# Retention layer, then windowed grouped-query attention over shared keys and values

A Trainium2 kernel in Tile, and a series of changes to it. Each change is traced through the code, then its result is given.

The setup block builds a relative-position bias table in DRAM; phase_a then applies retention to blocks of 512 rows and writes the residual stream to the `xmid` tiles, and phase_b reads them for windowed attention with sinks and writes `out`. Every projection splits its operands into float32r high and low parts and accumulates three TensorE products into four `pp` banks, while transposes, scores and state updates use four `rr` banks. Python generators interleave the projections of the next unit with the retention or attention of the present one through `drive`. Order on the chip comes from the dependencies between tiles: a tile takes a slot of its tag at its first write, and when every slot is taken a later tile of that tag waits until all accessors of an earlier one are done. All live SBUF pools share one partition budget; the Trainium skill's page "SBUF — State Buffer" gives 224 KiB active, less 16 KiB of DMA-descriptor scratch, which leaves 208 KiB.

## The inputs

The reference program's inputs, by name, type and shape:

~~~text
x: float32 [1, 2048, 1024]
a_norm_g: float32 [1, 1024]
a_w_in: float32 [1, 1024, 6144]
a_w_out: float32 [1, 2048, 1024]
kv_norm_g: float32 [1024]
w_kv: float32 [1024, 256]
k_norm_g: float32 [64]
rel_bias: float32 [32, 16]
b_norm_g: float32 [1, 1024]
b_w_in: float32 [1, 1024, 2048]
b_q_norm_g: float32 [1, 64]
b_sinks: float32 [1, 16]
b_w_out: float32 [1, 1024, 1024]
~~~

## The kernel

This version passes the check below.

~~~python
import math
from contextlib import ExitStack
import numpy as np
import concourse.bass as bass
import concourse.tile as tile
from concourse import mybir
from concourse.masks import make_identity
from concourse._compat import with_exitstack
F32 = mybir.dt.float32
F32R = mybir.dt.float32r
BF16 = mybir.dt.bfloat16
AF = mybir.ActivationFunctionType
ALU = mybir.AluOpType
AX = mybir.AxisListType
P = 128
D = 1024
KT = D // P
T = 512
MT = T // P
RH = 4
DK = 256
DV = 512
HD = 64
QH = 16
KVH = 2
GQ = QH // KVH
EPS = 1e-6
NBUCK = 32
WINDOW = 128
def drive(main, side, ratio):
    main_on = side_on = True
    while main_on or side_on:
        for _ in range(ratio):
            if main_on:
                main_on = next(main, "end") != "end"
        if side_on:
            side_on = next(side, "end") != "end"
@with_exitstack
def tile_yoco(ctx, tc, x, w_a, wo_a, w_kv, w_b, wo_b, ag, kvg, bg, kng, qng,
              relb, sinks, cos_t, sin_t, mask_t, vdec, epsd, onehot, out):
    nc = tc.nc
    S = x.shape[0]
    NG = S // T
    gamC = [float((1.0 - 2.0 ** (-5.0 - h)) ** 128) for h in range(RH)]
    dram = ctx.enter_context(tc.tile_pool(name="dram", bufs=1, space=bass.MemoryType.DRAM))
    const = ctx.enter_context(tc.tile_pool(name="const", bufs=1))
    xtp = ctx.enter_context(tc.tile_pool(name="xtp", bufs=1))
    wp = ctx.enter_context(tc.tile_pool(name="wp", bufs=3))
    x1p = ctx.enter_context(tc.tile_pool(name="x1p", bufs=MT))
    small = ctx.enter_context(tc.tile_pool(name="small", bufs=4))
    pp = ctx.enter_context(tc.tile_pool(name="pp", bufs=4, space=bass.MemoryType.PSUM))
    rr = ctx.enter_context(tc.tile_pool(name="rr", bufs=4, space=bass.MemoryType.PSUM))
    xmid = [dram.tile([P, D], F32, name=f"xmid{i}") for i in range(S // P)]
    ident = const.tile([P, P], F32, name="ident")
    make_identity(nc, ident)
    ident_r = const.tile([P, P], F32R, name="ident_r")
    nc.vector.tensor_copy(ident_r, ident)
    neghalf = const.tile([P, GQ], F32, name="neghalf")
    nc.vector.memset(neghalf, -0.5)
    def bank(name):
        return rr.tile([P, 512], F32, tag="rr", name=name)
    def rsqrt_mean(ss, n, width, name, eps=EPS):
        r = small.tile([P, width], F32, tag=f"r{width}", name=f"r_{name}")
        nc.gpsimd.tensor_scalar(r, ss, 1.0 / n, eps, op0=ALU.mult, op1=ALU.add)
        nc.gpsimd.tensor_tensor(r, r, neghalf[:, :width], op=ALU.pow)
        return r
    def wload(src, cols, name, kscale=None):
        kn = 1024 // cols
        raw = wp.tile([P, kn, cols], F32, tag="raw", name=f"raw_{name}")
        nc.sync.dma_start(raw, src)
        hi = wp.tile([P, kn, cols], F32R, tag="whi", name=f"whi_{name}")
        lo = wp.tile([P, kn, cols], F32R, tag="wlo", name=f"wlo_{name}")
        if kscale is None:
            nc.scalar.copy(hi, raw)
            nc.vector.tensor_tensor(lo, raw, hi.bitcast(F32), op=ALU.subtract)
        else:
            for k in range(kn):
                nc.scalar.mul(hi[:, k, :], raw[:, k, :], kscale[:, k : k + 1])
                nc.vector.scalar_tensor_tensor(
                    lo[:, k, :], raw[:, k, :], kscale[:, k : k + 1], hi[:, k, :].bitcast(F32),
                    op0=ALU.mult, op1=ALU.subtract)
        return hi, lo
    def proj(src, nk, xhi, xlo, feat, evac, name, kscale=None, cols=512):
        kn = 1024 // cols
        bk = [pp.tile([P, 512], F32, tag="pp", name=f"pp_{name}_{m}") for m in range(4)]
        for kp in range(nk // kn):
            hi, lo = wload(src[kp], cols, f"{name}_{kp}",
                           None if kscale is None else kscale[:, kp * kn : (kp + 1) * kn])
            for kk in range(kn):
                k = kp * kn + kk
                st, sp = k == 0, k == nk - 1
                for m in range(4):
                    sl = slice(m * P, (m + 1) * P)
                    o = bk[m][:, :cols]
                    if feat:
                        nc.tensor.matmul(o, hi[:, kk, sl], xhi[:, k, :], start=st, stop=False)
                        nc.tensor.matmul(o, hi[:, kk, sl], xlo[:, k, :], start=False, stop=False)
                        nc.tensor.matmul(o, lo[:, kk, sl], xhi[:, k, :], start=False, stop=sp)
                    else:
                        nc.tensor.matmul(o, xhi[:, k, sl], hi[:, kk, :], start=st, stop=False)
                        nc.tensor.matmul(o, xhi[:, k, sl], lo[:, kk, :], start=False, stop=False)
                        nc.tensor.matmul(o, xlo[:, k, sl], hi[:, kk, :], start=False, stop=sp)
            yield
        for m in range(4):
            evac(m, bk[m])
        yield
    def prep(rows, g, gb, name):
        xhi = xtp.tile([P, KT, T], F32R, tag="xhi", name=f"xhi_{name}")
        xlo = xtp.tile([P, KT, T], F32R, tag="xlo", name=f"xlo_{name}")
        for m in range(MT):
            xin = wp.tile([P, D], F32, tag="raw", name=f"xin_{name}_{m}")
            nc.sync.dma_start(xin, rows(m))
            junk = small.tile([P, D], BF16, tag="junk", bufs=1, name=f"jx_{name}_{m}")
            ss = small.tile([P, 1], F32, tag="ss1", name=f"ssx_{name}_{m}")
            nc.scalar.activation(junk, xin, AF.Square, accum_out=ss)
            r = rsqrt_mean(ss, D, 1, f"x_{name}_{m}")
            if gb is None:
                nc.vector.tensor_scalar_mul(xin, xin, r)
            else:
                nc.vector.scalar_tensor_tensor(xin, xin, r, gb, op0=ALU.mult, op1=ALU.mult)
            sl = slice(m * P, (m + 1) * P)
            for half in range(2):
                tp = bank(f"xt_{name}_{m}_{half}")
                for k in range(4):
                    kk = half * 4 + k
                    nc.tensor.transpose(tp[:, k * P : (k + 1) * P],
                                        xin[:, kk * P : (kk + 1) * P], ident)
                t3 = tp.rearrange("p (k t) -> p k t", k=4)
                ks = slice(half * 4, half * 4 + 4)
                nc.scalar.copy(xhi[:, ks, sl], t3)
                nc.vector.tensor_tensor(xlo[:, ks, sl], t3, xhi[:, ks, sl].bitcast(F32),
                                        op=ALU.subtract)
            yield
        return xhi, xlo
    def out_proj(src, ohi, olo, x1, dst, name):
        for half in range(2):
            hs = slice(half * 512, (half + 1) * 512)
            def evac(m, ps):
                nc.vector.tensor_tensor(x1[m][:, hs], x1[m][:, hs], ps, op=ALU.add)
                if dst is not None and half == 1:
                    nc.sync.dma_start(dst(m), x1[m])
            yield from proj(src[half], 4, ohi, olo, False, evac, f"{name}_{half}")
    def load_x1(rows, name):
        x1 = []
        for m in range(MT):
            t = x1p.tile([P, D], F32, tag="x1", name=f"x1_{name}_{m}")
            nc.sync.dma_start(t, rows(m))
            x1.append(t)
        return x1
    def phase_a(pa):
        cst = pa["const"]
        p1, p2, vp, gp = pa["p1"], pa["p2"], pa["v"], pa["g"]
        agb = cst.tile([P, D], F32, name="agb")
        nc.sync.dma_start(agb, ag.partition_broadcast(P))
        mask = cst.tile([P, P], F32, name="mask")
        nc.sync.dma_start(mask, mask_t)
        vd = cst.tile([P, RH], F32, name="vd")
        nc.sync.dma_start(vd, vdec)
        ep = cst.tile([P, RH], F32, name="ep")
        nc.sync.dma_start(ep, epsd)
        S32 = [cst.tile([P, 2, DV], F32, name=f"S{h}") for h in range(RH)]
        units = [(g, h) for g in range(NG) for h in range(RH)]
        nu = len(units)
        st = {}
        def main(u):
            g, h = units[u]
            n = f"a{u}"
            if h == 0:
                xt = yield from prep(lambda m: x[(g * MT + m) * P : (g * MT + m + 1) * P, :],
                                     g, agb, n)
                cs = p1.tile([P, T], F32, tag="cos", name=f"cos_{n}")
                sn = p1.tile([P, T], F32, tag="sin", name=f"sin_{n}")
                nc.sync.dma_start(cs, cos_t[:, g * T : (g + 1) * T])
                nc.sync.dma_start(sn, sin_t[:, g * T : (g + 1) * T])
                st["g"] = (xt, cs, sn)
            (xhi, xlo), cs, sn = st["g"]
            q = p2.tile([P, 2, T], F32, tag="q", name=f"q_{n}")
            k = p2.tile([P, 2, T], F32, tag="k", name=f"k_{n}")
            held = []
            def evac_qk(m, ps):
                held.append(ps)
                if m % 2:
                    dst = (q, k)[m // 2]
                    p_1, p_2 = held[m - 1], held[m]
                    t = [p2.tile([P, T], F32, tag="th", name=f"th_{n}_{m}_{i}") for i in range(2)]
                    nc.vector.tensor_tensor(dst[:, 0, :], p_1, cs, op=ALU.mult)
                    nc.vector.tensor_tensor(t[1], p_1, sn, op=ALU.mult)
                    nc.vector.tensor_tensor(t[0], p_2, sn, op=ALU.mult)
                    nc.vector.tensor_tensor(dst[:, 1, :], p_2, cs, op=ALU.mult)
                    nc.vector.tensor_tensor(dst[:, 0, :], dst[:, 0, :], t[0], op=ALU.subtract)
                    nc.vector.tensor_tensor(dst[:, 1, :], dst[:, 1, :], t[1], op=ALU.add)
            yield from proj(w_a[h, 0], KT, xhi, xlo, True, evac_qk, f"{n}qk")
            vhi, vlo, gate = [], [], []
            def evac_v(m, ps):
                a = vp.tile([P, DV], F32R, tag="vhi", name=f"vhi_{n}_{m}")
                b = vp.tile([P, DV], F32R, tag="vlo", name=f"vlo_{n}_{m}")
                nc.scalar.mul(a, ps, vd[:, h : h + 1])
                nc.vector.scalar_tensor_tensor(b, ps, vd[:, h : h + 1], a.bitcast(F32),
                                               op0=ALU.mult, op1=ALU.subtract)
                vhi.append(a)
                vlo.append(b)
            yield from proj(w_a[h, 1], KT, xhi, xlo, False, evac_v, f"{n}v")
            def evac_g(m, ps):
                a = gp.tile([P, DV], F32, tag="gate", name=f"gate_{n}_{m}")
                nc.scalar.activation(a, ps, AF.Silu)
                gate.append(a)
            yield from proj(w_a[h, 2], KT, xhi, xlo, False, evac_g, f"{n}g")
            st[u] = (q, k, vhi, vlo, gate)
        def ret(u):
            g, h = units[u]
            n = f"r{u}"
            q, k, vhi, vlo, gate = st.pop(u)
            if h == 0:
                st["x1"] = load_x1(lambda m: x[(g * MT + m) * P : (g * MT + m + 1) * P, :], n)
            ohi = p1.tile([P, 4, T], F32R, tag="ohi", name=f"ohi_{n}")
            olo = p1.tile([P, 4, T], F32R, tag="olo", name=f"olo_{n}")
            sp = bank(f"sc_{n}")
            for c in range(MT):
                sl = slice(c * P, (c + 1) * P)
                for d in range(2):
                    nc.tensor.matmul(sp[:, sl], k[:, d, sl], q[:, d, sl], start=d == 0, stop=d == 1)
            s = p1.tile([P, MT, P], F32, tag="s", name=f"s_{n}")
            nc.vector.tensor_tensor(s, sp.rearrange("p (c i) -> p c i", c=MT),
                                    mask.unsqueeze(1).to_broadcast([P, MT, P]), op=ALU.mult)
            shi = p1.tile([P, MT, P], F32R, tag="shi", name=f"shi_{n}")
            slo = p1.tile([P, MT, P], F32R, tag="slo", name=f"slo_{n}")
            nc.scalar.copy(shi, s)
            nc.vector.tensor_tensor(slo, s, shi.bitcast(F32), op=ALU.subtract)
            qhi = p1.tile([P, 2, T], F32R, tag="qhi", name=f"qhi_{n}")
            qlo = p1.tile([P, 2, T], F32R, tag="qlo", name=f"qlo_{n}")
            nc.scalar.copy(qhi, q)
            nc.vector.tensor_tensor(qlo, q, qhi.bitcast(F32), op=ALU.subtract)
            for c in range(MT):
                C = g * MT + c
                first, last = C == 0, C == NG * MT - 1
                sl = slice(c * P, (c + 1) * P)
                if c % 2 == 0 and not (C + 1 == NG * MT - 1 and False):
                    kp = bank(f"kt_{n}_{c}")
                    for cc in range(2):
                        for d in range(2):
                            nc.tensor.transpose(
                                kp[:, cc * DK + d * P : cc * DK + (d + 1) * P],
                                k[:, d, (c + cc) * P : (c + cc + 1) * P], ident)
                    khi = p2.tile([P, 2, DK], F32R, tag="khi", name=f"khi_{n}_{c}")
                    klo = p2.tile([P, 2, DK], F32R, tag="klo", name=f"klo_{n}_{c}")
                    k3 = kp.rearrange("p (c d) -> p c d", c=2)
                    nc.scalar.mul(khi, k3, gamC[h])
                    nc.vector.scalar_tensor_tensor(klo, k3, gamC[h], khi.bitcast(F32),
                                                   op0=ALU.mult, op1=ALU.subtract)
                dl = []
                if not last:
                    for d in range(2):
                        ps = bank(f"dl_{n}_{c}_{d}")
                        ds_ = slice(d * P, (d + 1) * P)
                        kh, kl = khi[:, c % 2, ds_], klo[:, c % 2, ds_]
                        nc.tensor.matmul(ps, kh, vhi[c], start=True, stop=False)
                        nc.tensor.matmul(ps, kh, vlo[c], start=False, stop=False)
                        nc.tensor.matmul(ps, kl, vhi[c], start=False, stop=True)
                        dl.append(ps)
                op = bank(f"o_{n}_{c}")
                if not first:
                    Shi, Slo = st["S", h]
                    for d in range(2):
                        nc.tensor.matmul(op, qhi[:, d, sl], Shi[:, d, :], start=d == 0, stop=False)
                        nc.tensor.matmul(op, qhi[:, d, sl], Slo[:, d, :], start=False, stop=False)
                        nc.tensor.matmul(op, qlo[:, d, sl], Shi[:, d, :], start=False, stop=False)
                nc.tensor.matmul(op, shi[:, c, :], vhi[c], start=first, stop=False)
                nc.tensor.matmul(op, shi[:, c, :], vlo[c], start=False, stop=False)
                nc.tensor.matmul(op, slo[:, c, :], vhi[c], start=False, stop=True)
                if not last:
                    for d in range(2):
                        if first:
                            nc.vector.tensor_copy(S32[h][:, d, :], dl[d])
                        else:
                            nc.vector.scalar_tensor_tensor(S32[h][:, d, :], S32[h][:, d, :],
                                                           gamC[h], dl[d], op0=ALU.mult, op1=ALU.add)
                    if c < MT - 1:
                        split_state(h, f"{n}_{c}")
                junk = small.tile([P, D], BF16, tag="junk", bufs=1, name=f"jo_{n}_{c}")
                ss = small.tile([P, 1], F32, tag="ss1", name=f"sso_{n}_{c}")
                nc.scalar.activation(junk[:, :DV], op, AF.Square, accum_out=ss)
                r = rsqrt_mean(ss, DV, 1, f"o_{n}_{c}", eps=ep[:, h : h + 1])
                og = gate[c]
                nc.vector.scalar_tensor_tensor(og, op, r, og, op0=ALU.mult, op1=ALU.mult)
                tp = bank(f"ot_{n}_{c}")
                for e in range(4):
                    nc.tensor.transpose(tp[:, e * P : (e + 1) * P], og[:, e * P : (e + 1) * P], ident)
                t3 = tp.rearrange("p (k t) -> p k t", k=4)
                nc.scalar.copy(ohi[:, :, sl], t3)
                nc.vector.tensor_tensor(olo[:, :, sl], t3, ohi[:, :, sl].bitcast(F32), op=ALU.subtract)
                yield
            if u + 1 < nu and (units[u + 1][0] > 0):
                split_state(units[u + 1][1], n)
            dst = None
            if h == RH - 1:
                dst = lambda m: xmid[g * MT + m]
            yield from out_proj(wo_a[h], ohi, olo, st["x1"], dst, f"ao{u}")
        def split_state(h, n):
            a = p1.tile([P, 2, DV], F32R, tag="Shi", name=f"Shi_{n}")
            b = p1.tile([P, 2, DV], F32R, tag="Slo", name=f"Slo_{n}")
            nc.scalar.copy(a, S32[h])
            nc.vector.tensor_tensor(b, S32[h], a.bitcast(F32), op=ALU.subtract)
            st["S", h] = (a, b)
        for _ in main(0):
            pass
        for u in range(nu):
            drive(main(u + 1) if u + 1 < nu else iter(()), ret(u), 2)
    def phase_b(pb):
        cst = pb["const"]
        p1, p2 = pb["p1"], pb["p2"]
        kvgs = cst.tile([P, KT], F32, name="kvgs")
        nc.sync.dma_start(kvgs, kvg)
        bgs = cst.tile([P, KT], F32, name="bgs")
        nc.sync.dma_start(bgs, bg)
        gq = cst.tile([P, HD], F32, name="gq")
        gk = cst.tile([P, HD], F32, name="gk")
        nc.sync.dma_start(gq, qng.partition_broadcast(P))
        nc.sync.dma_start(gk, kng.partition_broadcast(P))
        nc.vector.scalar_tensor_tensor(gk, gk, HD ** -0.5, gq, op0=ALU.mult, op1=ALU.mult)
        snk = cst.tile([P, QH], F32, name="snk")
        nc.sync.dma_start(snk, sinks.partition_broadcast(P))
        bias = cst.tile([P, QH, 2 * P], F32, name="bias")
        nc.sync.dma_start(bias, bass.AP(tensor=bdr.tensor, offset=bdr.offset + P - 1,
                                        ap=[[383, P], [P * 384, QH], [1, 2 * P]]))
        units = [(g, kv) for g in range(NG) for kv in range(KVH)]
        nu = len(units)
        st = {}
        def main(u):
            g, kv = units[u]
            n = f"b{u}"
            if kv == 0:
                st["xt"] = yield from prep(lambda m: xmid[g * MT + m], g, None, n)
                xhi, xlo = st["xt"]
                kst = p2.tile([P, KVH * 2, MT, P], F32R, tag="kst", name=f"kst_{n}")
                vst = p2.tile([P, MT, KVH * HD], F32, tag="vst", name=f"vst_{n}")
                st["kv", g] = (kst, vst)
                def evac_kv(m, ps):
                    sq = p1.tile([P, 512], F32, tag="sq", name=f"sqk_{n}_{m}")
                    nc.scalar.activation(sq[:, : KVH * HD], ps[:, : KVH * HD], AF.Square)
                    ss = small.tile([P, GQ], F32, tag="ss8", name=f"ssk_{n}_{m}")
                    nc.vector.tensor_reduce(ss[:, :KVH], sq[:, : KVH * HD].rearrange("p (h d) -> p h d", d=HD),
                                            axis=AX.X, op=ALU.add)
                    r = rsqrt_mean(ss[:, :KVH], HD, KVH, f"k_{n}_{m}")
                    kn = p1.tile([P, GQ, HD], F32, tag="qn", name=f"kn_{n}_{m}")[:, :KVH, :]
                    for v_ in range(KVH):
                        nc.vector.scalar_tensor_tensor(kn[:, v_, :], ps[:, v_ * HD : (v_ + 1) * HD],
                                                       r[:, v_ : v_ + 1], gk, op0=ALU.mult, op1=ALU.mult)
                    nc.scalar.copy(vst[:, m, :], ps[:, KVH * HD : 2 * KVH * HD])
                    kd = p1.tile([P, GQ, 2 * HD], F32R, tag="qs", name=f"kd_{n}_{m}")[:, : 2 * KVH, :].rearrange(
                        "p (a b) d -> p a b d", b=2)
                    nc.scalar.copy(kd[:, :, 0, 0:HD], kn)
                    nc.vector.tensor_tensor(kd[:, :, 1, 0:HD], kn, kd[:, :, 0, 0:HD].bitcast(F32),
                                            op=ALU.subtract)
                    nc.vector.tensor_copy(kd[:, :, :, HD : 2 * HD], kd[:, :, :, 0:HD].bitcast(F32))
                    tp = bank(f"ktp_{n}_{m}")
                    tr = tp.bitcast(F32R)
                    for j in range(4):
                        nc.tensor.transpose(tr[:, j * P : (j + 1) * P], kd[:, j // 2, j % 2, :], ident_r)
                    nc.vector.tensor_copy(kst[:, :, m, :], tp.rearrange("p (a t) -> p a t", a=4))
                yield from proj(w_kv, KT, xhi, xlo, False, evac_kv, f"{n}kv", kscale=kvgs, cols=256)
            xhi, xlo = st["xt"]
            qst = []
            def evac_q(m, ps):
                sq = p1.tile([P, 512], F32, tag="sq", name=f"sq_{n}_{m}")
                nc.scalar.activation(sq, ps, AF.Square)
                ss = small.tile([P, GQ], F32, tag="ss8", name=f"ssq_{n}_{m}")
                nc.vector.tensor_reduce(ss, sq.rearrange("p (h d) -> p h d", d=HD), axis=AX.X, op=ALU.add)
                r = rsqrt_mean(ss, HD, GQ, f"q_{n}_{m}")
                qn = p1.tile([P, GQ, HD], F32, tag="qn", name=f"qn_{n}_{m}")
                nc.vector.tensor_tensor(qn, ps.rearrange("p (h d) -> p h d", d=HD),
                                        r.unsqueeze(2).to_broadcast([P, GQ, HD]), op=ALU.mult)
                qs = p1.tile([P, GQ, 2 * HD], F32R, tag="qs", name=f"qs_{n}_{m}")
                nc.scalar.copy(qs[:, :, 0:HD], qn)
                nc.vector.tensor_tensor(qs[:, :, HD : 2 * HD], qn, qs[:, :, 0:HD].bitcast(F32),
                                        op=ALU.subtract)
                qT = p1.tile([P, GQ, P], F32R, tag="qst", bufs=7, name=f"qst_{n}_{m}")
                qst.append(qT)
                for half in range(2):
                    tp = bank(f"qtp_{n}_{m}_{half}")
                    tr = tp.bitcast(F32R)
                    for j in range(4):
                        nc.tensor.transpose(tr[:, j * P : (j + 1) * P], qs[:, half * 4 + j, :], ident_r)
                    dst = qT[:, half * 4 : half * 4 + 4, :]
                    t3 = tp.rearrange("p (a t) -> p a t", a=4)
                    if half:
                        nc.vector.tensor_copy(dst, t3)
                    else:
                        nc.scalar.copy(dst, t3)
            yield from proj(w_b[kv, 0], KT, xhi, xlo, False, evac_q, f"{n}q", kscale=bgs)
            st[u] = (qst, st["kv", g], st.get(("kv", g - 1)))
        def gates(u):
            n = f"b{u}"
            kv = units[u][1]
            xhi, xlo = st["xt"]
            gate = p1.tile([P, 4, T], F32, tag="gate", name=f"gate_{n}")
            st["gate", u] = gate
            def evac_g(m, ps):
                nc.scalar.activation(gate[:, m, :], ps, AF.Silu)
            yield from proj(w_b[kv, 1], KT, xhi, xlo, True, evac_g, f"{n}g", kscale=bgs)
        def attn(u):
            g, kv = units[u]
            n = f"t{u}"
            qst, cur, prev = st.pop(u)
            gate = st.pop(("gate", u))
            if kv == 0:
                st["x1"] = load_x1(lambda m: xmid[g * MT + m], n)
            ohi = p1.tile([P, 4, T], F32R, tag="ohi", name=f"ohi_{n}")
            olo = p1.tile([P, 4, T], F32R, tag="olo", name=f"olo_{n}")
            for m in range(MT):
                sl = slice(m * P, (m + 1) * P)
                b0 = 1 if g * MT + m == 0 else 0
                nb = 2 - b0
                w = nb * P
                if m:
                    runs = [(cur, m - 1, 2, 0)]
                elif b0:
                    runs = [(cur, 0, 1, 0)]
                else:
                    runs = [(prev, MT - 1, 1, 0), (cur, 0, 1, P)]
                mx = small.tile([P, GQ], F32, tag="mx", name=f"mx_{n}_{m}")
                nm = small.tile([P, GQ], F32, tag="nm", name=f"nm_{n}_{m}")
                es = small.tile([P, GQ], F32, tag="es", name=f"es_{n}_{m}")
                den = small.tile([P, GQ], F32, tag="den", name=f"den_{n}_{m}")
                snv = snk[:, kv * GQ : (kv + 1) * GQ]
                pT = {}
                for par in range(2):
                    pt = p1.tile([P, 4, 2 * P], F32, tag="P", bufs=2, name=f"P_{n}_{m}_{par}")
                    hs = slice(4 * par, 4 * par + 4)
                    for j in range(4):
                        h = 2 * j + par
                        if j % 2 == 0:
                            sp = bank(f"s_{n}_{m}_{h}")
                        o = sp[:, (j % 2) * 256 : (j % 2) * 256 + w]
                        for (kt, _), kb, kn, c0 in runs:
                            for hl in range(2):
                                nc.tensor.matmul(o[:, c0 : c0 + kn * P], qst[m][:, h, :],
                                                 kt[:, kv * 2 + hl, kb : kb + kn, :],
                                                 start=hl == 0, stop=hl == 1)
                        nc.vector.tensor_tensor_reduce(
                            out=pt[:, j, :w], in0=o, in1=bias[:, kv * GQ + h, b0 * P :],
                            scale=1.0, scalar=snv[:, h : h + 1],
                            op0=ALU.add, op1=ALU.max, accum_out=mx[:, 4 * par + j : 4 * par + j + 1])
                    nc.vector.tensor_scalar_mul(nm[:, hs], mx[:, hs], -1.0)
                    for j in range(4):
                        c = 4 * par + j
                        nc.scalar.activation(pt[:, j, :w], pt[:, j, :w], AF.Exp,
                                             bias=nm[:, c : c + 1], accum_out=den[:, c : c + 1])
                    sn = snv.rearrange("p (j t) -> p t j", t=2)[:, par, :]
                    nc.vector.tensor_tensor(es[:, hs], sn, mx[:, hs], op=ALU.subtract)
                    nc.scalar.activation(es[:, hs], es[:, hs], AF.Exp)
                    nc.vector.tensor_tensor(den[:, hs], den[:, hs], es[:, hs], op=ALU.add)
                    nc.vector.reciprocal(den[:, hs], den[:, hs])
                    for j in range(4):
                        c = 4 * par + j
                        nc.vector.tensor_scalar_mul(pt[:, j, :w], pt[:, j, :w], den[:, c : c + 1])
                    for b in range(nb):
                        tp = bank(f"pT_{n}_{m}_{b}_{par}")
                        for j in range(4):
                            nc.tensor.transpose(tp[:, j * P : (j + 1) * P],
                                                pt[:, j, b * P : (b + 1) * P], ident)
                        t = p2.tile([P, 512], F32, tag=f"pT{par}", name=f"pTs_{n}_{m}_{b}_{par}")
                        if b:
                            nc.vector.tensor_copy(t, tp)
                        else:
                            nc.scalar.copy(t, tp)
                        pT[b, par] = t
                    yield
                op = bank(f"o_{n}_{m}")
                for b in range(nb):
                    blk = m - 1 + b0 + b
                    vv = (cur if blk >= 0 else prev)[1][:, blk % MT, kv * HD : (kv + 1) * HD]
                    for par in range(2):
                        nc.tensor.matmul(op[par * HD : (par + 1) * HD, :], vv, pT[b, par],
                                         start=b == 0, stop=b == nb - 1)
                og = p1.tile([P, 4, P], F32, tag="og", name=f"og_{n}_{m}")
                nc.vector.tensor_tensor(og, op.rearrange("p (a t) -> p a t", a=4), gate[:, :, sl],
                                        op=ALU.mult)
                nc.scalar.copy(ohi[:, :, sl], og)
                nc.vector.tensor_tensor(olo[:, :, sl], og, ohi[:, :, sl].bitcast(F32), op=ALU.subtract)
                yield
            if u + 1 < nu:
                while next(st["main"], "end") != "end":
                    pass
                yield from gates(u + 1)
            dst = None
            if kv == KVH - 1:
                dst = lambda m: out[(g * MT + m) * P : (g * MT + m + 1) * P, :]
            yield from out_proj(wo_b[kv], ohi, olo, st["x1"], dst, f"bo{u}")
        for _ in main(0):
            pass
        for _ in gates(0):
            pass
        for u in range(nu):
            st["main"] = main(u + 1) if u + 1 < nu else iter(())
            drive(st["main"], attn(u), 1)
    with tc.tile_pool(name="setup", bufs=1) as sp_:
        oh = sp_.tile([NBUCK + 1, 384], F32, name="oh")
        nc.scalar.dma_start(oh, onehot)
        rb = sp_.tile([NBUCK + 1, QH], F32, name="rb")
        nc.vector.memset(rb, 1.0)
        nc.scalar.dma_start(rb[:NBUCK, :], relb)
        bp = bank("biasp")
        nc.tensor.matmul(bp[:QH, :384], rb, oh, start=True, stop=True)
        bsb = sp_.tile([QH, 384], F32, name="bsb")
        nc.vector.tensor_copy(bsb, bp[:QH, :384])
        bdr = dram.tile([QH, P, 384], F32, name="bdr")
        nc.scalar.dma_start(bdr, bsb.unsqueeze(1).to_broadcast([QH, P, 384]))
    with ExitStack() as es:
        mk = lambda name, bufs: es.enter_context(tc.tile_pool(name=name, bufs=bufs))
        phase_a(dict(const=mk("ca", 1), p1=mk("a1", 1), p2=mk("a2", 2), v=mk("av", 5), g=mk("ag", 4)))
    with ExitStack() as es:
        mk = lambda name, bufs: es.enter_context(tc.tile_pool(name=name, bufs=bufs))
        phase_b(dict(const=mk("cb", 1), p1=mk("b1", 1), p2=mk("b2", 2)))
def _xpos(seq):
    f = np.float32
    lin = np.arange(128, dtype=f) * (f(1) / f(127))
    lin[-1] = 1
    angle = (f(1) / np.power(10000.0, lin.astype(float)).astype(f)).astype(f)
    ph = (np.arange(seq, dtype=f)[:, None] * angle).astype(f).astype(float)
    return (np.ascontiguousarray(np.cos(ph).T.astype(f)), np.ascontiguousarray(np.sin(ph).T.astype(f)))
def _onehot():
    f = np.float32
    oh = np.zeros((NBUCK + 1, 384), f)
    for xx in range(384):
        dist = 255 - xx
        if not 0 <= dist < WINDOW:
            oh[NBUCK, xx] = -1e30
            continue
        me = NBUCK // 2
        if dist < me:
            b = dist
        else:
            v = np.log(f(dist) / f(me)) / f(math.log(128 / me)) * f(NBUCK - me)
            b = min(me + int(v), NBUCK - 1)
        oh[b, xx] = 1.0
    return oh
def _tiles(w):
    k, c = w.shape
    kn = 1024 // c
    return w.reshape(k // (kn * 128), kn, 128, c).transpose(0, 2, 1, 3)
def _layout(inputs):
    g = {k: np.asarray(v) for k, v in inputs.items()}
    seq = g["x"].shape[1]
    w = g["a_w_in"][0]
    a = []
    for h in range(RH):
        cols = []
        for base in (h * DK, D + h * DK):
            cols += [np.arange(base, base + DK, 2), np.arange(base + 1, base + DK, 2)]
        a.append([_tiles(w[:, np.concatenate(cols)]),
                  _tiles(w[:, 2 * D + h * DV : 2 * D + (h + 1) * DV]),
                  _tiles(w[:, 4 * D + h * DV : 4 * D + (h + 1) * DV])])
    wo = g["a_w_out"][0]
    bw, bo = g["b_w_in"][0], g["b_w_out"][0]
    h_ = np.arange(RH)
    gam = 1.0 - 2.0 ** (-5.0 - h_)
    idx = np.arange(128)[:, None] + 1.0
    cos, sin = _xpos(seq)
    arr = {
        "x": g["x"][0],
        "w_a": np.array(a),
        "wo_a": np.array([[_tiles(wo[h * 512 : (h + 1) * 512, c * 512 : (c + 1) * 512]) for c in range(2)]
                          for h in range(RH)]),
        "w_kv": _tiles(g["w_kv"]),
        "w_b": np.array([[_tiles(bw[:, s * D + kv * 512 : s * D + (kv + 1) * 512]) for s in range(2)]
                         for kv in range(KVH)]),
        "wo_b": np.array([[_tiles(bo[kv * 512 : (kv + 1) * 512, c * 512 : (c + 1) * 512]) for c in range(2)]
                          for kv in range(KVH)]),
        "ag": g["a_norm_g"][0],
        "kvg": g["kv_norm_g"].reshape(KT, P).T,
        "bg": g["b_norm_g"][0].reshape(KT, P).T,
        "kng": g["k_norm_g"],
        "qng": g["b_q_norm_g"][0],
        "relb": g["rel_bias"],
        "sinks": g["b_sinks"][0],
        "cos_t": cos,
        "sin_t": sin,
        "mask_t": np.triu(np.ones((128, 128), np.float32)),
        "vdec": (gam[None, :] ** -idx * DK ** -0.5).astype(np.float32),
        "epsd": (EPS * gam[None, :] ** (-2 * idx)).astype(np.float32),
        "onehot": _onehot(),
    }
    return {k: np.ascontiguousarray(v) for k, v in arr.items()}
def kernel(**inputs):
    import concourse.bacc as _bacc
    from concourse.bass_utils import run_bass_kernel_spmd as _run
    arrays = _layout(inputs)
    nc = _bacc.Bacc("TRN2", target_bir_lowering=False, num_devices=1)
    args = [nc.dram_tensor(f"in_{k}", v.shape, mybir.dt.from_np(v.dtype), kind="ExternalInput").ap()
            for k, v in arrays.items()]
    o = nc.dram_tensor("out_y", arrays["x"].shape, F32, kind="ExternalOutput").ap()
    with tile.TileContext(nc) as tc:
        tile_yoco(tc, *args, o)
    r = _run(nc, [{f"in_{k}": v for k, v in arrays.items()}], core_ids=[0])
    return r.results[0]["out_y"][None]
~~~

## The check

Each version is built for the chip and then run in the instruction-level simulator with its race detector on. The run must end, and the outputs must be finite and agree with the reference within bounds. A version can fail by a data race (a PSUM bank conflict among them), a semaphore race, a deadlock, NaN or inf, wrong values, a read of memory that it has not written, or a refusal by the build. The simulator fills memory that was never written with NaN and refuses most reads of bytes that still belong to an earlier tile. Tile gives a tile its slot at its first write; tiles of one tag take their slots in the order in which the code first writes them, while other ready work may be reordered; a deadlock over slots is found when the kernel is built.

## Change 1, to the kernel above

~~~diff
--- before.py
+++ after.py
@@ -319,9 +319,21 @@
         nc.vector.scalar_tensor_tensor(gk, gk, HD ** -0.5, gq, op0=ALU.mult, op1=ALU.mult)
         snk = cst.tile([P, QH], F32, name="snk")
         nc.sync.dma_start(snk, sinks.partition_broadcast(P))
+        oh = p2.tile([NBUCK + 1, 384], F32, tag="pT0", name="oh")
+        nc.sync.dma_start(oh, onehot)
+        rb = cst.tile([NBUCK + 1, QH], F32, name="rb")
+        nc.vector.memset(rb, 1.0)
+        nc.sync.dma_start(rb[:NBUCK, :], relb)
+        bp = bank("biasp")
+        nc.tensor.matmul(bp[:QH, :384], rb, oh, start=True, stop=True)
+        bsb = p2.tile([QH, 384], F32, tag="pT1", name="bsb")
+        nc.vector.tensor_copy(bsb, bp[:QH, :384])
+        bdr = dram.tile([QH, 384], F32, name="bdr")
+        nc.sync.dma_start(bdr, bsb)
         bias = cst.tile([P, QH, 2 * P], F32, name="bias")
-        nc.sync.dma_start(bias, bass.AP(tensor=bdr.tensor, offset=bdr.offset + P - 1,
-                                        ap=[[383, P], [P * 384, QH], [1, 2 * P]]))
+        skew = bass.AP(tensor=bdr.tensor, offset=bdr.offset + P - 1,
+                       ap=[[-1, P], [384, QH], [1, 2 * P]])
+        nc.sync.dma_start(bias, skew)
         units = [(g, kv) for g in range(NG) for kv in range(KVH)]
         nu = len(units)
         st = {}
@@ -493,18 +505,6 @@
         for u in range(nu):
             st["main"] = main(u + 1) if u + 1 < nu else iter(())
             drive(st["main"], attn(u), 1)
-    with tc.tile_pool(name="setup", bufs=1) as sp_:
-        oh = sp_.tile([NBUCK + 1, 384], F32, name="oh")
-        nc.scalar.dma_start(oh, onehot)
-        rb = sp_.tile([NBUCK + 1, QH], F32, name="rb")
-        nc.vector.memset(rb, 1.0)
-        nc.scalar.dma_start(rb[:NBUCK, :], relb)
-        bp = bank("biasp")
-        nc.tensor.matmul(bp[:QH, :384], rb, oh, start=True, stop=True)
-        bsb = sp_.tile([QH, 384], F32, name="bsb")
-        nc.vector.tensor_copy(bsb, bp[:QH, :384])
-        bdr = dram.tile([QH, P, 384], F32, name="bdr")
-        nc.scalar.dma_start(bdr, bsb.unsqueeze(1).to_broadcast([QH, P, 384]))
     with ExitStack() as es:
         mk = lambda name, bufs: es.enter_context(tc.tile_pool(name=name, bufs=bufs))
         phase_a(dict(const=mk("ca", 1), p1=mk("a1", 1), p2=mk("a2", 2), v=mk("av", 5), g=mk("ag", 4)))
~~~

The bias setup moves from its own pool into phase_b, bdr shrinks to one row of 384 values per head, and the bias load reads it through skew with a partition step of -1. Two things are to be checked: whether skew addresses the same element of bdr for every partition, head and column, after bdr is written, and whether oh and bsb release their pT0 and pT1 slots before attn needs them.

`skew` starts at element P - 1 = 127, so partition p, head h and column c read element 127 - p + 384h + c. The kernel before the diff reads 127 + 383p + 49152h + c of a [QH, P, 384] copy, which is row p, entry 127 - p + c of head h: the same value. The new extremes are 0 and 127 + 5760 + 255 = 6142, inside 6144 elements. The pattern names `bdr.tensor`, so the load follows `nc.sync.dma_start(bdr, bsb)`.

oh and bsb need 1536 bytes each of 2048-byte slots. The last reader of oh is the bias matmul, and the last reader of bsb is the store to bdr. Neither waits on attn, so both slots come free.

What decides is the form of the pattern. Its dims are [-1, 128], [384, 16] and [1, 256]. A head step of 384 does not merge with a run of 256, and bias is [128, 16, 256], so dim 0 of the DRAM source keeps the step of -1. The compiler takes a backward step through DRAM only in a dim after dim 0, so this load cannot be compiled.

Verdict: the build refuses it.

Result: the version was refused by the build.

~~~text
ValueError: I-12383: neuron-cc cannot compile the DMA traced at kernel.py:336. Its source access pattern on bdr_12380 is [[-1, 128], [384, 16], [1, 256]] ([step, count] in elements, after Bass reshaped it to match the other side), starting at element 127. Dim 0 has a step of -1, and only a later dim may step backwards through DRAM. Issue one DMA for each step of dim 0, or copy in forward order and reorder afterwards (a matmul with a flipped identity reverses the partitions of finite values).
  line 594, in kernel: r = _run(nc, [{f"in_{k}": v for k, v in arrays.items()}], core_ids=[0])
~~~

## Change 2, to the kernel above

~~~diff
--- before.py
+++ after.py
@@ -25,6 +25,7 @@
 KVH = 2
 GQ = QH // KVH
 EPS = 1e-6
+RB, WB, PB = 2, 2, 3
 NBUCK = 32
 WINDOW = 128
 def drive(main, side, ratio):
@@ -66,10 +67,10 @@
         return r
     def wload(src, cols, name, kscale=None):
         kn = 1024 // cols
-        raw = wp.tile([P, kn, cols], F32, tag="raw", name=f"raw_{name}")
+        raw = wp.tile([P, kn, cols], F32, tag="raw", bufs=RB, name=f"raw_{name}")
         nc.sync.dma_start(raw, src)
-        hi = wp.tile([P, kn, cols], F32R, tag="whi", name=f"whi_{name}")
-        lo = wp.tile([P, kn, cols], F32R, tag="wlo", name=f"wlo_{name}")
+        hi = wp.tile([P, kn, cols], F32R, tag="whi", bufs=WB, name=f"whi_{name}")
+        lo = wp.tile([P, kn, cols], F32R, tag="wlo", bufs=WB, name=f"wlo_{name}")
         if kscale is None:
             nc.scalar.copy(hi, raw)
             nc.vector.tensor_tensor(lo, raw, hi.bitcast(F32), op=ALU.subtract)
@@ -108,7 +109,7 @@
         xhi = xtp.tile([P, KT, T], F32R, tag="xhi", name=f"xhi_{name}")
         xlo = xtp.tile([P, KT, T], F32R, tag="xlo", name=f"xlo_{name}")
         for m in range(MT):
-            xin = wp.tile([P, D], F32, tag="raw", name=f"xin_{name}_{m}")
+            xin = wp.tile([P, D], F32, tag="raw", bufs=RB, name=f"xin_{name}_{m}")
             nc.sync.dma_start(xin, rows(m))
             junk = small.tile([P, D], BF16, tag="junk", bufs=1, name=f"jx_{name}_{m}")
             ss = small.tile([P, 1], F32, tag="ss1", name=f"ssx_{name}_{m}")
@@ -291,10 +292,13 @@
                 yield
             if u + 1 < nu and (units[u + 1][0] > 0):
                 split_state(units[u + 1][1], n)
+            st["o", u] = (ohi, olo, st["x1"])
+        def out_a(u):
+            g, h = units[u]
             dst = None
             if h == RH - 1:
                 dst = lambda m: xmid[g * MT + m]
-            yield from out_proj(wo_a[h], ohi, olo, st["x1"], dst, f"ao{u}")
+            yield from out_proj(wo_a[h], *st.pop(("o", u)), dst, f"ao{u}")
         def split_state(h, n):
             a = p1.tile([P, 2, DV], F32R, tag="Shi", name=f"Shi_{n}")
             b = p1.tile([P, 2, DV], F32R, tag="Slo", name=f"Slo_{n}")
@@ -305,6 +309,8 @@
             pass
         for u in range(nu):
             drive(main(u + 1) if u + 1 < nu else iter(()), ret(u), 2)
+            for _ in out_a(u):
+                pass
     def phase_b(pb):
         cst = pb["const"]
         p1, p2 = pb["p1"], pb["p2"]
@@ -335,13 +341,14 @@
                 vst = p2.tile([P, MT, KVH * HD], F32, tag="vst", name=f"vst_{n}")
                 st["kv", g] = (kst, vst)
                 def evac_kv(m, ps):
-                    sq = p1.tile([P, 512], F32, tag="sq", name=f"sqk_{n}_{m}")
+                    sq = p1.tile([P, 512], F32, tag="qn", name=f"sqk_{n}_{m}")
                     nc.scalar.activation(sq[:, : KVH * HD], ps[:, : KVH * HD], AF.Square)
                     ss = small.tile([P, GQ], F32, tag="ss8", name=f"ssk_{n}_{m}")
                     nc.vector.tensor_reduce(ss[:, :KVH], sq[:, : KVH * HD].rearrange("p (h d) -> p h d", d=HD),
                                             axis=AX.X, op=ALU.add)
                     r = rsqrt_mean(ss[:, :KVH], HD, KVH, f"k_{n}_{m}")
-                    kn = p1.tile([P, GQ, HD], F32, tag="qn", name=f"kn_{n}_{m}")[:, :KVH, :]
+                    kn = p1.tile([P, 512], F32, tag="qn", name=f"kn_{n}_{m}")[
+                        :, : KVH * HD].rearrange("p (h d) -> p h d", d=HD)
                     for v_ in range(KVH):
                         nc.vector.scalar_tensor_tensor(kn[:, v_, :], ps[:, v_ * HD : (v_ + 1) * HD],
                                                        r[:, v_ : v_ + 1], gk, op0=ALU.mult, op1=ALU.mult)
@@ -361,12 +368,13 @@
             xhi, xlo = st["xt"]
             qst = []
             def evac_q(m, ps):
-                sq = p1.tile([P, 512], F32, tag="sq", name=f"sq_{n}_{m}")
+                sq = p1.tile([P, 512], F32, tag="qn", name=f"sq_{n}_{m}")
                 nc.scalar.activation(sq, ps, AF.Square)
                 ss = small.tile([P, GQ], F32, tag="ss8", name=f"ssq_{n}_{m}")
                 nc.vector.tensor_reduce(ss, sq.rearrange("p (h d) -> p h d", d=HD), axis=AX.X, op=ALU.add)
                 r = rsqrt_mean(ss, HD, GQ, f"q_{n}_{m}")
-                qn = p1.tile([P, GQ, HD], F32, tag="qn", name=f"qn_{n}_{m}")
+                qn = p1.tile([P, 512], F32, tag="qn", name=f"qn_{n}_{m}").rearrange(
+                    "p (h d) -> p h d", d=HD)
                 nc.vector.tensor_tensor(qn, ps.rearrange("p (h d) -> p h d", d=HD),
                                         r.unsqueeze(2).to_broadcast([P, GQ, HD]), op=ALU.mult)
                 qs = p1.tile([P, GQ, 2 * HD], F32R, tag="qs", name=f"qs_{n}_{m}")
@@ -424,7 +432,7 @@
                 snv = snk[:, kv * GQ : (kv + 1) * GQ]
                 pT = {}
                 for par in range(2):
-                    pt = p1.tile([P, 4, 2 * P], F32, tag="P", bufs=2, name=f"P_{n}_{m}_{par}")
+                    pt = p1.tile([P, 4, 2 * P], F32, tag="P", bufs=PB, name=f"P_{n}_{m}_{par}")
                     hs = slice(4 * par, 4 * par + 4)
                     for j in range(4):
                         h = 2 * j + par
@@ -478,21 +486,27 @@
                 nc.scalar.copy(ohi[:, :, sl], og)
                 nc.vector.tensor_tensor(olo[:, :, sl], og, ohi[:, :, sl].bitcast(F32), op=ALU.subtract)
                 yield
-            if u + 1 < nu:
-                while next(st["main"], "end") != "end":
-                    pass
-                yield from gates(u + 1)
+            st["o", u] = (ohi, olo, st["x1"])
+        def out_b(u):
+            g, kv = units[u]
             dst = None
             if kv == KVH - 1:
                 dst = lambda m: out[(g * MT + m) * P : (g * MT + m + 1) * P, :]
-            yield from out_proj(wo_b[kv], ohi, olo, st["x1"], dst, f"bo{u}")
+            yield from out_proj(wo_b[kv], *st.pop(("o", u)), dst, f"bo{u}")
+        def filler(u):
+            if u > 0:
+                yield from out_b(u - 1)
+            if u + 1 < nu:
+                yield from main(u + 1)
+                yield from gates(u + 1)
         for _ in main(0):
             pass
         for _ in gates(0):
             pass
         for u in range(nu):
-            st["main"] = main(u + 1) if u + 1 < nu else iter(())
-            drive(st["main"], attn(u), 1)
+            drive(filler(u), attn(u), 1)
+        for _ in out_b(nu - 1):
+            pass
     with tc.tile_pool(name="setup", bufs=1) as sp_:
         oh = sp_.tile([NBUCK + 1, 384], F32, name="oh")
         nc.scalar.dma_start(oh, onehot)
~~~

The output projections leave ret and attn for out_a and for out_b inside filler, raw, whi and wlo drop to two slots, sq shares the qn tag, and P gets three slots. Two things are to be checked: whether the single-slot gate, ohi and olo can always be released while filler(u) and attn(u) interleave, and whether out_b(u - 1) still reads its own x1 after attn(u) calls load_x1.

attn(u) first writes ohi and olo in its third step, while out_b(u - 1) needs six steps, so the old pair still has readers. Those readers use pp, raw, whi, wlo and x1. attn(u), while it waits, holds og and rr banks, which out_b does not use. The matmuls of out_b(u - 1) therefore finish and free the pair. gates(u + 1) writes gate last in filler(u); in filler(0) that is step ten, before attn(0) traces m = 3. Its activations wait with four pp banks, and attn touches no pp bank, so the last `gate[:, :, sl]` read completes. attn(u) waits on out_b(u - 1), gates(u + 1) waits on attn(u), and out_b(u - 1) waits on neither. No two sequences compete for the two raw, whi and wlo slots: out_a runs after its drive has ended, out_b, main and gates follow one another in filler, and ret and attn load no weights. In the shared qn slot, sq ends with the reduce from which r is made, and qn is first written by a multiply that takes r.

`st["o", u] = (ohi, olo, st["x1"])` keeps the list itself, and out_b(u - 1) pops it, so a new `st["x1"]` does not change its tiles. load_x1 runs in attn(u) when kv is 0. Its four DMA writes need the four x1 slots, and these stay held until the old tiles' last access, `nc.sync.dma_start(dst(m), x1[m])` in out_b(u - 1).

Verdict: it passes the check.

Result: the version passed the check.

## Change 3, on top of change 2

~~~diff
--- before.py
+++ after.py
@@ -25,7 +25,7 @@
 KVH = 2
 GQ = QH // KVH
 EPS = 1e-6
-RB, WB, PB = 2, 2, 3
+RB, WB, PB = 2, 2, 2
 NBUCK = 32
 WINDOW = 128
 def drive(main, side, ratio):
@@ -341,14 +341,13 @@
                 vst = p2.tile([P, MT, KVH * HD], F32, tag="vst", name=f"vst_{n}")
                 st["kv", g] = (kst, vst)
                 def evac_kv(m, ps):
-                    sq = p1.tile([P, 512], F32, tag="qn", name=f"sqk_{n}_{m}")
+                    sq = p1.tile([P, 512], F32, tag="sq", name=f"sqk_{n}_{m}")
                     nc.scalar.activation(sq[:, : KVH * HD], ps[:, : KVH * HD], AF.Square)
                     ss = small.tile([P, GQ], F32, tag="ss8", name=f"ssk_{n}_{m}")
                     nc.vector.tensor_reduce(ss[:, :KVH], sq[:, : KVH * HD].rearrange("p (h d) -> p h d", d=HD),
                                             axis=AX.X, op=ALU.add)
                     r = rsqrt_mean(ss[:, :KVH], HD, KVH, f"k_{n}_{m}")
-                    kn = p1.tile([P, 512], F32, tag="qn", name=f"kn_{n}_{m}")[
-                        :, : KVH * HD].rearrange("p (h d) -> p h d", d=HD)
+                    kn = p1.tile([P, GQ, HD], F32, tag="qn", name=f"kn_{n}_{m}")[:, :KVH, :]
                     for v_ in range(KVH):
                         nc.vector.scalar_tensor_tensor(kn[:, v_, :], ps[:, v_ * HD : (v_ + 1) * HD],
                                                        r[:, v_ : v_ + 1], gk, op0=ALU.mult, op1=ALU.mult)
@@ -400,7 +399,7 @@
             n = f"b{u}"
             kv = units[u][1]
             xhi, xlo = st["xt"]
-            gate = p1.tile([P, 4, T], F32, tag="gate", name=f"gate_{n}")
+            gate = p2.tile([P, 4, T], F32, tag="gate", name=f"gate_{n}")
             st["gate", u] = gate
             def evac_g(m, ps):
                 nc.scalar.activation(gate[:, m, :], ps, AF.Silu)
~~~

The gate of phase_b moves from p1 to p2, PB drops from three to two, and evac_kv gets its own sq tag again while evac_q still places both tiles under qn. Two things are to be checked: whether all pools live in phase_b fit the SBUF partition with the second gate slot and the sq slot, and whether sq and qn of evac_q can take turns in the one qn slot.

phase_b keeps xtp at 32 KiB, wp at 3 tags × 2 × 4 = 24, x1p at 16 and bias at 16. b1 holds sq 2, qn 2, qs 4, qst 28, ohi 8, olo 8, P 8 and og 2, which is 62. b2 holds kst 16, vst 4, pT0 4, pT1 4 and gate 16, which is 44. The sum is 194 KiB; const, small and the narrow cb tiles add under 5. That is inside the 208 KiB which the Trainium skill's SBUF page leaves per partition.

In evac_q the only reader of sq is the `nc.vector.tensor_reduce` that makes ss. qn is first written by a multiply that takes r, and r is computed from ss, so sq is finished before qn needs the slot. The next sq waits for the copy and the subtract that read qn. These need the qs slot, freed by eight transposes into rr banks, which drain into qst. The fourth qst tile of u + 1 needs the m = 0 tile of u. evac_q comes in filler's fifth step or later, and attn traces m = 0 in its first three, so each wait points to earlier work.

Verdict: it passes the check.

Result: the version passed the check.

## Change 4, on top of change 2

~~~diff
--- before.py
+++ after.py
@@ -25,7 +25,7 @@
 KVH = 2
 GQ = QH // KVH
 EPS = 1e-6
-RB, WB, PB = 2, 2, 3
+RB, WB, PB = 2, 2, 2
 NBUCK = 32
 WINDOW = 128
 def drive(main, side, ratio):
@@ -309,8 +309,6 @@
             pass
         for u in range(nu):
             drive(main(u + 1) if u + 1 < nu else iter(()), ret(u), 2)
-            for _ in out_a(u):
-                pass
     def phase_b(pb):
         cst = pb["const"]
         p1, p2 = pb["p1"], pb["p2"]
@@ -400,7 +398,7 @@
             n = f"b{u}"
             kv = units[u][1]
             xhi, xlo = st["xt"]
-            gate = p1.tile([P, 4, T], F32, tag="gate", name=f"gate_{n}")
+            gate = p2.tile([P, 4, T], F32, tag="gate", name=f"gate_{n}")
             st["gate", u] = gate
             def evac_g(m, ps):
                 nc.scalar.activation(gate[:, m, :], ps, AF.Silu)
~~~

The loop that runs out_a after each drive in phase_a is removed, the gate of phase_b moves to p2, and PB drops from three to two. Two things are to be checked: whether the pools of phase_b fit the SBUF partition with two gate slots, and whether every xmid tile is written in phase_a before prep and load_x1 read it in phase_b.

phase_b keeps xtp at 32 KiB, wp at 3 tags × 2 × 4 = 24, x1p at 16 and bias at 16. b1 holds qn 2, qs 4, qst 28, ohi 8, olo 8, P 8 and og 2, which is 60. b2 holds kst 16, vst 4, pT0 4, pT1 4 and gate 16, which is 44. That is 192 KiB, and const, small and the narrow cb tiles add under 5, so the pools fit 208.

An xmid tile is filled by `nc.sync.dma_start(dst(m), x1[m])` in out_proj when dst is `lambda m: xmid[g * MT + m]`, and out_a makes that lambda. out_a is a generator, so its body runs only when it is iterated. The loop of phase_a now holds just `drive(main(u + 1) if u + 1 < nu else iter(()), ret(u), 2)`, and ret ends by storing `st["o", u]`.

After its constants phase_b runs main(0), whose prep issues `nc.sync.dma_start(xin, rows(m))` with rows(0) = xmid[0]. All 128 × 1024 values of that tile are unwritten, so the read delivers NaN.

Verdict: it produces NaN or inf.

Result: the version produced NaN or inf.

~~~text
NonfiniteError: xmid0_78 has 131072 nan elements, 100%
~~~

## Change 5, on top of change 2

~~~diff
--- before.py
+++ after.py
@@ -25,7 +25,7 @@
 KVH = 2
 GQ = QH // KVH
 EPS = 1e-6
-RB, WB, PB = 2, 2, 3
+RB, WB, PB = 3, 2, 2
 NBUCK = 32
 WINDOW = 128
 def drive(main, side, ratio):
@@ -292,13 +292,10 @@
                 yield
             if u + 1 < nu and (units[u + 1][0] > 0):
                 split_state(units[u + 1][1], n)
-            st["o", u] = (ohi, olo, st["x1"])
-        def out_a(u):
-            g, h = units[u]
             dst = None
             if h == RH - 1:
                 dst = lambda m: xmid[g * MT + m]
-            yield from out_proj(wo_a[h], *st.pop(("o", u)), dst, f"ao{u}")
+            yield from out_proj(wo_a[h], ohi, olo, st["x1"], dst, f"ao{u}")
         def split_state(h, n):
             a = p1.tile([P, 2, DV], F32R, tag="Shi", name=f"Shi_{n}")
             b = p1.tile([P, 2, DV], F32R, tag="Slo", name=f"Slo_{n}")
@@ -309,8 +306,6 @@
             pass
         for u in range(nu):
             drive(main(u + 1) if u + 1 < nu else iter(()), ret(u), 2)
-            for _ in out_a(u):
-                pass
     def phase_b(pb):
         cst = pb["const"]
         p1, p2 = pb["p1"], pb["p2"]
@@ -400,7 +395,7 @@
             n = f"b{u}"
             kv = units[u][1]
             xhi, xlo = st["xt"]
-            gate = p1.tile([P, 4, T], F32, tag="gate", name=f"gate_{n}")
+            gate = p2.tile([P, 4, T], F32, tag="gate", name=f"gate_{n}")
             st["gate", u] = gate
             def evac_g(m, ps):
                 nc.scalar.activation(gate[:, m, :], ps, AF.Silu)
~~~

The output projection of phase_a returns from out_a to the end of ret, RB becomes three and PB two, WB stays at two, and the gate of phase_b moves to p2. Two things are to be checked: whether out_proj in ret(u) and proj in main(u + 1) can always obtain pp banks and whi and wlo slots when interleaved, and whether the pools of phase_b fit the SBUF partition.

main(1) yields 15 times, five per proj: four weight loads and one evac. drive takes two steps of main(1) for each step of ret(0), and ret(0) yields four times in its c loop. Its fifth step therefore starts out_proj after ten steps of main(1), with qk and v done. That step first writes the four pp banks of ao0_0 and loads its weight pair 0. In the sixth round main(1) loads pairs 0 and 1 of a1g, and then ret(0) loads pair 1 of ao0_0.

Slots of whi go in that order. Once pair 0 of ao0_0 is consumed, the two a1g pairs hold both whi slots. Their readers are the a1g matmuls, which need pp banks; all four belong to ao0_0. Those banks are freed by evac, after matmuls that read pair 1 of ao0_0. That pair waits for a whi slot held by a1g. The circle is closed, and a third raw slot only stages more data before it.

The pools of phase_b do fit: 32 + 28 + 16 + 16 + 60 + 44 = 196 KiB and under 5 of small tiles, against 208. The deadlock stands in phase_a.

Verdict: it deadlocks.

Result: the version deadlocked.

~~~text
DeadlockException: Deadlock detected!
Tile cos_a4_3052 (needed by I-3054, InstDMACopy from kernel.py::174) is waiting for a slot of tag 'cos' of pool 'a1' (bufs=1); all of that tag's slots are held by cos_a0_239.
Tile sin_a4_3053 (needed by I-3055, InstDMACopy from kernel.py::175) is waiting for a slot of tag 'sin' of pool 'a1' (bufs=1); all of that tag's slots are held by sin_a0_240.
Tile x1_r4_0_3761 (needed by I-3762, InstDMACopy from kernel.py::148) is waiting for a slot of tag 'x1' of pool 'x1p' (bufs=4); all of that tag's slots are held by x1_r0_0_723, x1_r0_1_725, x1_r0_2_727, x1_r0_3_729.
Tile pp_a1g_0_1162 (needed by I-1172, InstMatmult from kernel.py::101) is waiting for a slot of tag 'pp' of pool 'pp' (bufs=4); all of that tag's slots are held by pp_ao0_0_0_1128, pp_ao0_0_1_1129, pp_ao0_0_2_1130, pp_ao0_0_3_1131.
[cut]
~~~

## Change 6, on top of change 2

~~~diff
--- before.py
+++ after.py
@@ -25,7 +25,7 @@
 KVH = 2
 GQ = QH // KVH
 EPS = 1e-6
-RB, WB, PB = 2, 2, 3
+RB, WB, PB = 3, 2, 2
 NBUCK = 32
 WINDOW = 128
 def drive(main, side, ratio):
@@ -368,13 +368,12 @@
             xhi, xlo = st["xt"]
             qst = []
             def evac_q(m, ps):
-                sq = p1.tile([P, 512], F32, tag="qn", name=f"sq_{n}_{m}")
+                sq = p1.tile([P, 512], F32, tag="sq", name=f"sq_{n}_{m}")
                 nc.scalar.activation(sq, ps, AF.Square)
                 ss = small.tile([P, GQ], F32, tag="ss8", name=f"ssq_{n}_{m}")
                 nc.vector.tensor_reduce(ss, sq.rearrange("p (h d) -> p h d", d=HD), axis=AX.X, op=ALU.add)
                 r = rsqrt_mean(ss, HD, GQ, f"q_{n}_{m}")
-                qn = p1.tile([P, 512], F32, tag="qn", name=f"qn_{n}_{m}").rearrange(
-                    "p (h d) -> p h d", d=HD)
+                qn = p1.tile([P, GQ, HD], F32, tag="qn", name=f"qn_{n}_{m}")
                 nc.vector.tensor_tensor(qn, ps.rearrange("p (h d) -> p h d", d=HD),
                                         r.unsqueeze(2).to_broadcast([P, GQ, HD]), op=ALU.mult)
                 qs = p1.tile([P, GQ, 2 * HD], F32R, tag="qs", name=f"qs_{n}_{m}")
@@ -400,7 +399,7 @@
             n = f"b{u}"
             kv = units[u][1]
             xhi, xlo = st["xt"]
-            gate = p1.tile([P, 4, T], F32, tag="gate", name=f"gate_{n}")
+            gate = p2.tile([P, 4, T], F32, tag="gate", name=f"gate_{n}")
             st["gate", u] = gate
             def evac_g(m, ps):
                 nc.scalar.activation(gate[:, m, :], ps, AF.Silu)
~~~

RB becomes three and PB two, evac_q gets a separate sq tag while evac_kv keeps both tiles under qn, and the gate of phase_b moves to p2. Two things are to be checked: whether the pools live in phase_b fit the SBUF partition with the added raw, sq and gate slots, and whether sq and kn of evac_kv can take turns in the one qn slot.

phase_b keeps xtp at 32 KiB, wp at (3 + 2 + 2) × 4 = 28, x1p at 16 and bias at 16. b1 holds sq 2, qn 2, qs 4, qst 28, ohi 8, olo 8, P 8 and og 2, which is 62. b2 holds kst 16, vst 4, pT0 4, pT1 4 and gate 16, which is 44. That is 198 KiB, and const, small and the narrow cb tiles add under 5, inside 208.

In evac_kv the only reader of sq is the `nc.vector.tensor_reduce` that makes ss. kn is first written by a `scalar_tensor_tensor` that takes r, and r is computed from ss, so the slot is free by then. The next sq waits for the copy and the subtract that read kn into kd. kd takes the qs slot once the previous kd has gone through four transposes into one rr bank.

That bank drains into kst. The kst slot of group g - 1 has its last reader in attn of (g, 1) at m = 0. evac_kv of group g + 1 comes in filler's thirteenth step, after six of out_b, four of prep and two weight loads; attn has twelve. Each of these waits points backwards.

Verdict: it passes the check.

Result: the version passed the check.

## Change 7, on top of change 2

~~~diff
--- before.py
+++ after.py
@@ -25,7 +25,7 @@
 KVH = 2
 GQ = QH // KVH
 EPS = 1e-6
-RB, WB, PB = 2, 2, 3
+RB, WB, PB = 3, 2, 3
 NBUCK = 32
 WINDOW = 128
 def drive(main, side, ratio):
@@ -67,10 +67,10 @@
         return r
     def wload(src, cols, name, kscale=None):
         kn = 1024 // cols
-        raw = wp.tile([P, kn, cols], F32, tag="raw", bufs=RB, name=f"raw_{name}")
+        raw = wp.tile([P, kn, cols], F32, tag="raw", name=f"raw_{name}")
         nc.sync.dma_start(raw, src)
-        hi = wp.tile([P, kn, cols], F32R, tag="whi", bufs=WB, name=f"whi_{name}")
-        lo = wp.tile([P, kn, cols], F32R, tag="wlo", bufs=WB, name=f"wlo_{name}")
+        hi = wp.tile([P, kn, cols], F32R, tag="whi", name=f"whi_{name}")
+        lo = wp.tile([P, kn, cols], F32R, tag="wlo", name=f"wlo_{name}")
         if kscale is None:
             nc.scalar.copy(hi, raw)
             nc.vector.tensor_tensor(lo, raw, hi.bitcast(F32), op=ALU.subtract)
@@ -109,7 +109,7 @@
         xhi = xtp.tile([P, KT, T], F32R, tag="xhi", name=f"xhi_{name}")
         xlo = xtp.tile([P, KT, T], F32R, tag="xlo", name=f"xlo_{name}")
         for m in range(MT):
-            xin = wp.tile([P, D], F32, tag="raw", bufs=RB, name=f"xin_{name}_{m}")
+            xin = wp.tile([P, D], F32, tag="raw", name=f"xin_{name}_{m}")
             nc.sync.dma_start(xin, rows(m))
             junk = small.tile([P, D], BF16, tag="junk", bufs=1, name=f"jx_{name}_{m}")
             ss = small.tile([P, 1], F32, tag="ss1", name=f"ssx_{name}_{m}")
@@ -400,7 +400,7 @@
             n = f"b{u}"
             kv = units[u][1]
             xhi, xlo = st["xt"]
-            gate = p1.tile([P, 4, T], F32, tag="gate", name=f"gate_{n}")
+            gate = p2.tile([P, 4, T], F32, tag="gate", name=f"gate_{n}")
             st["gate", u] = gate
             def evac_g(m, ps):
                 nc.scalar.activation(gate[:, m, :], ps, AF.Silu)
~~~

The raw, whi and wlo tiles lose their bufs arguments and take the wp default of three, PB stays at three, and the gate of phase_b moves to p2. Two things are to be checked: whether all pools live in phase_b, with three P slots and two gate slots, fit the SBUF partition, and whether each gate slot is released by attn before gates writes it again.

phase_b keeps xtp at 2 × 16 = 32 KiB, x1p at 4 × 4 = 16 and bias at 16. wp now gives raw, whi and wlo three slots of 4 KiB each, 36 in all. b1 holds qn 2, qs 4, qst 7 × 4 = 28, ohi 8, olo 8, P 3 × 4 = 12 and og 2, which is 64. b2 needs kst 16, vst 4, pT0 4, pT1 4 and gate 2 × 8 = 16, which is 44.

These alone come to 32 + 36 + 16 + 16 + 64 + 44 = 208 KiB, the whole of 224 less 16 of DMA scratch. ident and ident_r add 1 KiB, junk adds 2, and the narrow tiles of cb and small add more than 1. b2 is opened last, after the other 164 KiB and those small tiles, so fewer than 44 KiB remain and the pool cannot be placed.

The gate slots themselves are in order. The slot of gate u is written again by gates(u + 2) inside filler(u + 1), and that starts after `drive(filler(u), attn(u), 1)` has returned, with the last og multiply already traced. The fit alone decides.

Verdict: the build refuses it.

Result: the version was refused by the build.

~~~text
ValueError: Not enough space for pool "b2" with 44 kb per partition, max_allocated=0 in MemoryType.SB. There was 39.0625 kb per partition left
  Pool allocated at kernel.py:526
  line 607, in kernel: tile_yoco(tc, *args, o)
~~~
